# A change to a kernel

A Trainium2 kernel in raw Bass. Each change is traced through the code before it is run; then its result is given, and at the end why.

## The inputs

From the reference program:

~~~python
D_MODEL = 1024
BATCH = 1
SEQ = 128
DEPTH = 2
DEC_BATCH = 1
DEC_SEQ = 128
PAST_LEN = 128
GRID_W = 64
N_EVEN = (DEPTH + 1) // 2
N_ODD = DEPTH // 2
POOL_WINDOWS = (2, 4, 8, 16)
POOL_GROUPS = 4
POOL_GROUP_DIM = D_MODEL // 8
POOL_DIM = POOL_GROUPS * POOL_GROUP_DIM
HEAD_DIM = 64
N_Q_HEADS = (D_MODEL // 2) // HEAD_DIM
N_KV_HEADS = 2
Q_PER_KV = N_Q_HEADS // N_KV_HEADS
Q_DIM = N_Q_HEADS * HEAD_DIM
KV_DIM = N_KV_HEADS * HEAD_DIM
ATTN_WINDOW = 128
ATTN_BLOCK = 128
ATTN_SCALE = HEAD_DIM ** -0.5
ROPE_BASE = 10000.0
ROPE_AXIS_DIM = HEAD_DIM // 2
IN_AB = POOL_DIM + Q_DIM + 2 * KV_DIM
MIX_AB = POOL_DIM + Q_DIM
CONV_DIM = D_MODEL
CONV_WIDTH = 31
N_GROUPS = 4
EXPERTS_PER_GROUP = 4
N_EXPERTS = N_GROUPS * EXPERTS_PER_GROUP
TOP_K_IN_GROUP = 2
EXPERT_HIDDEN = D_MODEL // 2
EPS = 1e-6
NEG_BIG = -1e30
kernel_name = "hybrid_pool_swa_conformer_hmoe_dit_step"
~~~

The reference program's inputs, by name, type and shape:

~~~text
x_prompt: float32 [1, 128, 1024]
x_sample: float32 [1, 128, 1024]
cache_k: float32 [1, 1, 128, 2, 64]
cache_v: float32 [1, 1, 128, 2, 64]
c: float32 [1, 1024]
c_ctx: float32 [1024]
w_ada: float32 [2, 1024, 6144]
b_ada: float32 [2, 6144]
norm_mix_g: float32 [2, 1024]
norm_ffn_g: float32 [2, 1024]
w_in_ab: float32 [1, 1024, 1280]
pool_w: float32 [1, 4, 128, 128]
pool_scale: float32 [1, 512]
attn_sink: float32 [1, 8]
w_out_ab: float32 [1, 1024, 1024]
conv_w1: float32 [1, 1024, 2048]
conv_b1: float32 [1, 2048]
conv_dw: float32 [1, 31, 1024]
conv_dw_b: float32 [1, 1024]
conv_ln_g: float32 [1, 1024]
conv_ln_b: float32 [1, 1024]
conv_w2: float32 [1, 1024, 1024]
conv_b2: float32 [1, 1024]
router_grp: float32 [2, 1024, 4]
router_exp: float32 [2, 4, 1024, 4]
moe_w1: float32 [2, 16, 1024, 512]
moe_w3: float32 [2, 16, 1024, 512]
moe_w2: float32 [2, 16, 512, 1024]
final_g: float32 [1024]
~~~

## The kernel

This version passes the check below. Parts that the changes do not touch are left out, as marked.

~~~python
from contextlib import ExitStack
import numpy as np
import concourse.bass as bass
from concourse import mybir
P = 128
ALU = mybir.AluOpType
ACT = mybir.ActivationFunctionType
F32 = mybir.dt.float32
AX = mybir.AxisListType
D = 1024
DC = D // P
TG = 128
NT = 2 * TG
HD = 64
NH = 8
NE = 16
FF = 512
FC = FF // P
EPS = 1e-6
SCALE = HD ** -0.5
TAPS = 31
HALF = TAPS // 2
UL = TG + 2 * HALF
WINDOWS = (2, 4, 8, 16)
APAD = 8
AL = TG + 2 * APAD
PE_CHUNKS = (0, 7)
DVE_CHUNKS = ((1, 2, 3), (4, 5, 6))
UNROLL = 3
DIAGS = 16
BLOCK = 8
SLOTS = 6
PAIRS = NE // 2
CAP = 64
LIMITS = (CAP + 0.5, 2 * CAP + 0.5)
TW = 512
C_ID, C_ROT, C_COS, C_SIN, C_CNT, C_SEL, C_IOTA, C_UPPER = 0, 128, 256, 384, 512, 1024, 1026, 1154
C_W = 1282
V_NMIX, V_NFFN, V_FIN, V_CB1, V_DWB, V_LNG, V_LNB, V_CB2, V_PSC, V_CCTX, V_C = (
    0, 16, 32, 40, 56, 64, 72, 80, 88, 92, 100)
V_ROWS = 108
def ada_keys(l, *parts):
    return [("ada", l, 2 * p + h) for p in parts for h in range(2)]
ADA_NORM_0 = ada_keys(0, 0, 1)
ADA_PROJ_0 = ada_keys(0, 2, 3)
ADA_SOFTMAX_0 = ada_keys(0, 4)
ADA_ROUTE = (ada_keys(0, 5) + ada_keys(1, 0, 1), ada_keys(1, 5))
ADA_CONV = ada_keys(1, 2, 3, 4)
def weight_stream():
    moe = lambda l: [(k, l, 2 * i + u) for i in range(PAIRS) for k in ("w1", "w3", "w2") for u in range(2)]
    return (ADA_NORM_0 + [("in", 0, n) for n in range(3)] + ADA_PROJ_0 + ADA_SOFTMAX_0
            + [("out", 0, n) for n in range(2)] + ADA_ROUTE[0] + moe(0)
            + [("cw1", 1, n) for n in (0, 2, 1, 3)] + ADA_CONV
            + [("cw2", 1, n) for n in range(2)] + ADA_ROUTE[1] + moe(1))
STREAM = weight_stream()
ADA = {key: n for n, key in enumerate(k for k in STREAM if k[0] == "ada")}
TILE = {key: n for n, key in enumerate(STREAM)}
def backbone(nc, x_prompt, x_sample, cache_k, cache_v, c, c_ctx, w_ada, b_ada, norm_mix_g, norm_ffn_g,
# ... lines 59 to 61 left out
    with ExitStack() as ctx:
        def sb(name, shape, dt=F32):
            return ctx.enter_context(nc.sbuf_tensor(name, shape, dt))
        def sem(name):
            return ctx.enter_context(nc.semaphore(name))
        ps = ctx.enter_context(nc.psum_tensor("ps", [P, 8, 512], F32))
# ... lines 68 to 70 left out
        ps_norm = ps[:, 5, 0:NT]
# ... lines 72 to 75 left out
        ones = sb("ones", [P, P])
# ... lines 77 to 81 left out
        sq = sb("sq", [P, DC, NT])
        vec = sb("vec", [P, V_ROWS])
        bias = sb("bias", [P, 2, 48])
# ... lines 85 to 91 left out
        gain = sb("gain", [P, 2, 2, DC, 2])
# ... lines 93 to 123 left out
        upad = work[:, 0:DC * 2 * UL].rearrange("p (c g t) -> p c g t", c=DC, g=2)
# ... lines 125 to 172 left out
        mod_done = sem("mod_done")
# ... lines 174 to 177 left out
        mod_taken = sem("mod_taken")
        x_ready = [sem(f"x_ready{n}") for n in range(5)]
        sq_ready = [sem(f"sq_ready{n}") for n in range(5)]
        ss_done = [sem(f"ss_done{n}") for n in range(5)]
# ... lines 182 to 201 left out
        pooled_ready = sem("pooled_ready")
        pool_done = sem("pool_done")
        mix_ready = sem("mix_ready")
        glu_done = sem("glu_done")
        sig_ready = sem("sig_ready")
        u_ready = sem("u_ready")
        tap_done = sem("tap_done")
        conv_ready = sem("conv_ready")
        mean_done = sem("mean_done")
        mean_ready = sem("mean_ready")
        cent_ready = sem("cent_ready")
        csq_ready = sem("csq_ready")
        var_done = sem("var_done")
# ... lines 215 to 253 left out
        def wtile(key):
            w = ring[:, TILE[key] % SLOTS, :]
            return w.rearrange("p (k n) -> p k n", k=FC if key[0] == "w2" else DC)
        def landed(eng, key):
            n = TILE[key]
            eng.wait_ge(slot_full[n % SLOTS], 16 * (n // SLOTS + 1))
        def used(eng, key):
            eng.wait_ge(tiles_used, TILE[key] + 1)
        def product(eng, done, kind, l, k):
            if k % 4 < 2:
                eng.wait_ge(done, k // 4 + 1)
            else:
                used(eng, (kind, l, k // 4))
        SOURCE = {
# ... lines 268 to 273 left out
        LAST_IN = ("in", 0, 2)
        block = ctx.enter_context(nc.Block())
        @block.sync
        def _(sp):
            def load(key):
                n = TILE[key]
                src = SOURCE[key[0]](key[1], key[2])
                width = src.shape[1]
                dst = ring[:, n % SLOTS, 0:DC * width].rearrange("p (k n) -> p k n", k=DC)
                if n >= SLOTS:
                    sp.wait_ge(tiles_used, n - SLOTS + 1)
                sp.dma_start(dst, src.rearrange("(k p) n -> p k n", p=P)).then_inc(slot_full[n % SLOTS], 16)
            for g, x in enumerate((x_prompt, x_sample)):
                sp.dma_start(xtok[:, g, :], x[0]).then_inc(s_x, 16)
            sp.wait_ge(small_issued, 2)
            for key in STREAM[:TILE["w1", 0, 0]]:
                load(key)
            def load_experts(l):
                first = TILE["w1", l, 0]
                with sp.Fori(0, PAIRS) as i:
                    for j, w in enumerate((moe_w1, moe_w3, moe_w2)):
                        for u in range(2):
                            n = first + 2 * j + u
                            k = FC if j == 2 else DC
                            dst = ring[:, n % SLOTS, :].rearrange("p (k n) -> p k n", k=k)
                            src = w[l, bass.ds(i * 2 + u, 1)].rearrange("o (k p) n -> p (o k) n", p=P)
                            sp.wait_ge(tiles_used, i * 6 + (n - SLOTS + 1))
                            sp.dma_start(dst, src).then_inc(slot_full[n % SLOTS], 16)
            load_experts(0)
            for key in STREAM[TILE["w2", 0, NE - 1] + 1:TILE["w1", 1, 0]]:
                load(key)
            load_experts(1)
            for g, y in enumerate((y_prompt, y_sample)):
                sp.wait_ge(out_ready[g], 2)
                sp.dma_start(y[0], xtok[:, g, :]).then_inc(s_out, 16)
            sp.wait_ge(s_out, 64)
        @block.tensor
        def _(pe):
            def mm(out, lhsT, rhs, start=True, stop=True):
                return nc.tensor.matmul(out, lhsT, rhs, start=start, stop=stop, skip_group_check=True)
            def ada_rows(key):
                landed(pe, key)
                w = wtile(key)
                if ADA[key]:
                    pe.wait_ge(part_ready, ADA[key])
                for k in range(DC):
                    q = 32 * (k % 4)
                    last = mm(ps_part[q:q + 32, :], csil[:, k, :], w[:, k, :], k < 4, k >= 4)
                last.then_inc(tiles_used, 1)
            def ada_turn(key):
                n = ADA[key]
                pe.wait_ge(part_ready, n + 1)
                for m in range(4):
                    last = mm(ps_ada[:, 4 * key[2] + m, :], part[:, n % 2, m * P:(m + 1) * P], sel)
                last.then_inc(mod_done, 1)
            def ada(keys):
                for j, key in enumerate(keys):
                    ada_rows(key)
                    if j:
                        ada_turn(keys[j - 1])
                ada_turn(keys[-1])
            def column_sums(dst, src, ready, count, done):
                for k in range(DC):
                    pe.wait_ge(ready, count(k))
                    last = mm(dst, ones[:, :], src[:, k, :], k == 0, k == DC - 1)
                last.then_inc(done, 1)
            def norm_sums(n):
                column_sums(ps_norm, sq, sq_ready[n], lambda k: k + 1, ss_done[n])
            pe.wait_ge(s_cst, 16)
            pe.wait_ge(s_x, 32)
            for k in range(DC):
                for g in range(2):
                    last = nc.tensor.transpose(psx[:, k, g * TG:(g + 1) * TG], xtok[:, g, k * P:(k + 1) * P],
                                               ident)
# ... lines 348 to 359 left out
            pe.wait_ge(s_fill, 2)
            mm(ps[:, 4, 256:256 + NH], ones[0:1, :],
               sinkrow[0:1, :].rearrange("o (i r) -> o r i", r=2)).then_inc(s_vt, 1)
            pe.wait_ge(s_csil, 1)
            pe.wait_ge(s_prep, 1)
            norm_sums(0)
            ada(ADA_NORM_0)
            def project(key, out, ready=None):
                landed(pe, key)
                w = wtile(key)
                for m in range(4):
                    for k in range(DC):
                        if ready is not None and m == 0:
                            pe.wait_ge(ready, k + 1)
                        last = mm(out(m), w[:, k, m * P:(m + 1) * P], hT[:, k, :], k == 0, k == DC - 1)
                last.then_inc(tiles_used, 1)
            project(("in", 0, 0), lambda m: psx[:, m, :], h_ready[0])
            project(("in", 0, 1), lambda m: psx[:, 4 + m, :])
            landed(pe, LAST_IN)
            w = ring[:, TILE[LAST_IN] % SLOTS, 0:DC * 2 * P].rearrange("p (k n) -> p k n", k=DC)
# ... lines 380 to 395 left out
            for r in range(2):
                lo, hi = 64 * r, 64 * r + 64
                for i in range(4):
                    kv = (2 * i + r) // 4
                    mm(ps[:, r, i * P:(i + 1) * P], qT[lo:hi, i, 0:TG], kT[lo:hi, int(kv != r), 0:TG])
            nc_last = None
            for r in range(2):
                lo, hi = 64 * r, 64 * r + 64
                for i in range(4):
                    kv = (2 * i + r) // 4
                    at = (i % 2) * 2 * P
                    b = 2 + 2 * r + i // 2
                    mm(ps[:, b, at:at + P], qT[lo:hi, i, TG:NT], kT[lo:hi, int(kv != r), TG:NT])
                    nc_last = mm(ps[:, b, at + P:at + 2 * P], qT[lo:hi, i, TG:NT], ckT[lo:hi, int(kv != r), :])
            nc_last.then_inc(scores_done, 1)
            pe.wait_ge(mod_taken, 2)
            ada(ADA_SOFTMAX_0)
            for n in range(24):
                if n % 8 == 0:
                    pe.wait_ge(probs_ready, n // 8 + 1)
                last = nc.tensor.transpose(ps[:, n // 4, (n % 4) * P:(n % 4 + 1) * P], probs[:, n, :], ident)
                if n % 4 == 3:
# ... lines 418 to 433 left out
            for n in range(2):
# ... lines 435 to 437 left out
                for m in range(4):
                    for k in range(DC):
                        last = mm(psx[:, 4 * n + m, :], w[:, k, m * P:(m + 1) * P], mixT[:, k, :],
                                  k == 0, k == DC - 1)
                    if m == 1:
                        last.then_inc(y_done[0], 1)
                last.then_inc(tiles_used, 1)
            norm_sums(1)
            def moe(l, n):
                for k in range(DC):
                    pe.wait_ge(h_ready[n], k + 1)
                    for g in range(2):
                        last = mm(ps_logit[:, g, 0:20], hT[:, k, g * TG:(g + 1) * TG],
                                  wr[:, l, k, :], k == 0, k == DC - 1)
                last.then_inc(route_done, 1)
                for g in range(2):
                    for k in range(DC):
                        last = nc.tensor.transpose(ps[:, 2 * g + k // 4, (k % 4) * P:(k % 4 + 1) * P],
                                                   hT[:, k, g * TG:(g + 1) * TG], ident)
                        if k % 4 == 3:
                            last.then_inc(htok_done, 1)
                pe.wait_ge(mod_taken, (3, 6)[l])
                ada(ADA_ROUTE[l])
                pe.wait_ge(mask_ready, l + 1)
                mm(ps_rank[:, 0, :], upper, mask[:, 0, :])
                mm(ps_rank[:, 1, :], upper, mask[:, 1, :], True, False)
                mm(ps_rank[:, 1, :], ones[:, :], mask[:, 0, :], False, True)
                mm(ps_rank[:, 2, :], ones[:, :], mask[:, 0, :], True, False)
                mm(ps_rank[:, 2, :], ones[:, :], mask[:, 1, :], False, True).then_inc(rank_done, 1)
                pe.wait_ge(htok_ready, 4 * l + 4)
                for b in range(4):
                    mm(ps[:, b, :], zrow[0:1, 0:P], zrow[0:1, :])
                pe.wait_ge(gate_ready, l + 1)
                first = TILE["w1", l, 0]
                tiles = [first + j for j in range(6)]
                w1, w3, w2 = ([ring[:, tiles[2 * j + u] % SLOTS, :].rearrange("p (k n) -> p k n", k=k)
                               for u in range(2)] for j, k in ((0, DC), (1, DC), (2, FC)))
                with pe.Fori(0, PAIRS) as i:
                    n = i + l * PAIRS
                    def tile_landed(j):
                        pe.wait_ge(slot_full[tiles[j] % SLOTS], i * 16 + 16 * (tiles[j] // SLOTS + 1))
                    way = pe.value_load(path[0:1, bass.ds(i, 1)], min_val=0, max_val=2)
                    def compact(r, last_round):
                        pe.wait_ge(pick_ready[r], n + (l + 1 if r == 0 else 1))
                        for g in range(2):
                            last = nc.tensor.transpose(ps[:, 7, g * TG:(g + 1) * TG], pick_gate[:, g, :], ident)
# ... lines 484 to 546 left out
                    with pe.Else():
# ... lines 548 to 552 left out
                        with pe.Else():
                            pe.wait_ge(gdiag_ready, n + 1)
                            mm(ps[:, 4, :], ones[:, :], gate_diag).then_inc(gatebc_done, 1)
                            pe.wait_ge(gatebc_ready, n + 1)
                            for u in range(2):
# ... lines 558 to 584 left out
            for h in range(2):
                for half, j in ((0, 0), (1, 2)):
# ... lines 587 to 589 left out
                    for m in range(4):
                        b = (4 * h + m) % 6
                        if half == 0 and 4 * h + m >= 6:
                            pe.wait_ge(u_ready, 4 * h + m - 5)
                        for k in range(DC):
                            if h == 0 and half == 0 and m == 0:
                                pe.wait_ge(h_ready[2], k + 1)
                            last = mm(ps[:, b, half * NT:(half + 1) * NT], w[:, k, m * P:(m + 1) * P],
                                      hT[:, k, :], k == 0, k == DC - 1)
                        if half and m < 3:
                            last.then_inc(glu_done, 1)
                    last.then_inc(tiles_used, 1)
            pe.wait_ge(mod_taken, 5)
            for n in range(len(PE_CHUNKS) * (TAPS + 1)):
                j, t = divmod(n, TAPS + 1)
                k = PE_CHUNKS[j]
                if t == 0:
                    pe.wait_ge(u_ready, max(k + 1, 4))
                pe.wait_ge(diag_ready, n + 1)
                rows = upad[:, k, :, t:t + TG] if t < TAPS else ones[:, 0:1].unsqueeze(2).to_broadcast([P, 2, TG])
                last = mm(ps[:, 2 + j, 0:NT], diag[:, n % DIAGS, :], rows, t == 0, t == TAPS)
                last.then_inc(diag_used if t < TAPS else dconv_done, 1)
                b = n // BLOCK
                if n % BLOCK == BLOCK - 1 and b <= len(ADA_CONV):
# ... lines 614 to 617 left out
            pe.wait_ge(conv_ready, 1)
            pe.wait_ge(dconv_ready, len(PE_CHUNKS))
            column_sums(ps[:, 5, 0:NT], conv, conv_ready, lambda k: 1, mean_done)
            column_sums(ps[:, 4, 0:NT], sq, csq_ready, lambda k: k + 1, var_done)
            for n in range(2):
# ... lines 623 to 627 left out
                        if n == 0 and m == 0:
                            pe.wait_ge(cs_ready, k + 1)
                        last = mm(psx[:, 4 * n + m, :], w[:, k, m * P:(m + 1) * P], hT[:, k, :],
                                  k == 0, k == DC - 1)
                    if m == 1:
                        last.then_inc(y_done[2], 1)
                last.then_inc(tiles_used, 1)
            norm_sums(3)
            moe(1, 3)
            norm_sums(4)
            pe.wait_ge(hpre_ready[4], DC)
            for g in range(2):
                for k in range(DC):
                    last = nc.tensor.transpose(ps[:, 2 * g + k // 4, (k % 4) * P:(k % 4 + 1) * P],
# ... lines 642 to 644 left out
        def _(act):
            def vrow(at, src):
                n = src.shape[0] // P
                act.dma_start(rows_v[at:at + n, :], src.rearrange("(r p) -> r p", p=P)).then_inc(s_rows, 16)
# ... lines 649 to 661 left out
            act.dma_start(sinkrow[:, :], attn_sink).then_inc(s_rows, 16)
            act.sem_inc(small_issued, 1)
            act.wait_ge(s_vec, 1)
            act.wait_ge(s_fill, 1)
            nc.scalar.activation(csil[:, :, 0:2].rearrange("p k g -> p g k"), vec[:, V_CCTX:V_CCTX + 2 * DC].rearrange("p (g k) -> p g k", g=2),
                                 ACT.Silu).then_inc(s_csil, 1)
            def norm_act(n, shift, meanwhile=None):
                for k in range(DC):
                    act.wait_ge(x_ready[n], k + 1)
                    nc.scalar.activation(sq[:, k, :], xT[:, k, :], ACT.Square).then_inc(sq_ready[n], 1)
                act.wait_ge(ss_done[n], 1)
                nc.scalar.activation(root[:, :], ps_norm, ACT.Sqrt, bias=eps[:, 0:1],
                                     scale=1.0 / D).then_inc(root_ready[n], 1)
                if meanwhile is not None:
                    meanwhile()
                if shift is None:
                    return
                for k in range(DC):
                    act.wait_ge(hpre_ready[n], k + 1)
                    for g in range(2):
                        last = nc.scalar.activation(hT[:, k, g * TG:(g + 1) * TG], hT[:, k, g * TG:(g + 1) * TG],
                                                    ACT.Identity, bias=mod[:, shift[0], shift[1] + k, g:g + 1])
                    last.then_inc(h_ready[n], 1)
            def take_part(keys):
                for key in keys:
                    n = ADA[key]
                    used(act, key)
                    if n >= 2:
                        act.wait_ge(mod_done, n - 1)
                    nc.scalar.activation(part[:, n % 2, :], ps_part, ACT.Copy).then_inc(part_ready, 1)
            act.wait_ge(s_fill, 2)
# ... lines 693 to 715 left out
            nc.scalar.activation(esink[:, :, :], esink[:, :, :], ACT.Exp).then_inc(exp_ready, 1)
            take_part(ADA_SOFTMAX_0)
            for b in (1, 3, 5):
                act.wait_ge(pt_done, b + 1)
                nc.scalar.activation(probsT[:, 4 * b:4 * b + 4, :], ps[:, b, :], ACT.Copy).then_inc(pt_ready, 1)
            act.wait_ge(pv_done, 1)
            nc.scalar.activation(mixT[:, 4:8, :], psx[:, 0:4, :], ACT.Copy).then_inc(mix_ready, 1)
            norm_act(1, (0, 24))
            def moe_act(l):
                for b in range(4):
                    act.wait_ge(htok_done, 4 * l + b + 1)
                    nc.scalar.activation(htok[:, b // 2, (b % 2) * 512:(b % 2 + 1) * 512], ps[:, b, :],
                                         ACT.Copy).then_inc(htok_ready, 1)
                take_part(ADA_ROUTE[l])
                act.wait_ge(gexp_in, l + 1)
                nc.scalar.activation(rs[:, 2:4, :], rs[:, 0:2, :], ACT.Exp).then_inc(gexp_out, 1)
                nc.scalar.activation(rg[:, 1], rg[:, 0], ACT.Exp).then_inc(gexp_out, 1)
                act.wait_ge(gate_ready, l + 1)
                first = TILE["w1", l, 0]
                with act.Fori(0, PAIRS) as i:
                    n = i + l * PAIRS
                    way = act.value_load(path[0:1, bass.ds(i, 1)], min_val=0, max_val=2)
                    def compact(r, last_round):
                        act.wait_ge(gather_done[r], n * 2 + 1)
                        nc.scalar.activation(hsel[:, 0:4, :], ps[:, 4, :].rearrange("p (k j) -> p k j", k=4),
                                             ACT.Copy).then_inc(hsel_lo[r], 1)
                        act.wait_ge(hid_done[r], n * 2 + 1)
                        nc.scalar.activation(sil, ps[:, 6, :], ACT.Silu).then_inc(sil_ready[r], 1)
                        act.wait_ge(turn_done[r], n * 2 + 1)
                        nc.scalar.activation(hidT[:, 0:2, :], ps[:, 6, 0:2 * P].rearrange("p (f j) -> p f j", f=2),
                                             ACT.Copy).then_inc(hidT_lo[r], 1)
                        act.wait_ge(ysel_done[r], n * 2 + 1)
                        nc.scalar.activation(ysel[:, 0:512], ps[:, 4, :], ACT.Copy).then_inc(ysel_lo[r], 1)
                    with act.If(way == 0):
                        compact(0, True)
                        act.sem_inc(hsel_lo[1], 1)
                        act.sem_inc(sil_ready[1], 1)
                        act.sem_inc(hidT_lo[1], 1)
                        act.sem_inc(ysel_lo[1], 1)
                        act.sem_inc(dense_sil_ready, 2 * FC)
                    with act.Else():
                        with act.If(way == 1):
                            compact(0, False)
                            compact(1, True)
                            act.sem_inc(dense_sil_ready, 2 * FC)
                        with act.Else():
                            for u in range(2):
                                for m in range(FC):
                                    act.wait_ge(dense_done, n * 2 * FC + (FC * u + m + 1))
                                    if u:
                                        act.wait_ge(dense_act_ready, n * 2 * FC + (m + 1))
                                    nc.scalar.activation(dense_sil[:, m, :], ps[:, 4 + m, 0:NT],
                                                         ACT.Silu).then_inc(dense_sil_ready, 1)
                            for r in range(2):
                                act.sem_inc(hsel_lo[r], 1)
                                act.sem_inc(sil_ready[r], 1)
                                act.sem_inc(hidT_lo[r], 1)
                                act.sem_inc(ysel_lo[r], 1)
            moe_act(0)
            norm_act(2, (1, 0))
            def sigmoids(a, b):
                for m in range(a, b):
                    if m % 4 == 3:
                        used(act, ("cw1", 1, 2 + m // 4))
                    else:
                        act.wait_ge(glu_done, 3 * (m // 4) + m % 4 + 1)
                    nc.scalar.activation(sq[:, m, :], ps[:, m % 6, NT:2 * NT], ACT.Sigmoid,
                                         bias=vec[:, V_CB1 + DC + m:V_CB1 + DC + m + 1]).then_inc(sig_ready, 1)
            def diagonals(b):
                for n in range(b * BLOCK, (b + 1) * BLOCK):
                    j, t = divmod(n, TAPS + 1)
                    k = PE_CHUNKS[j]
                    if n >= DIAGS:
                        before = n - DIAGS
                        if before % (TAPS + 1) == TAPS:
                            act.wait_ge(dconv_done, before // (TAPS + 1) + 1)
                        else:
                            act.wait_ge(diag_used, before - before // (TAPS + 1) + 1)
                    tap = dw[:, k, t:t + 1] if t < TAPS else vec[:, V_DWB + k:V_DWB + k + 1]
                    nc.scalar.activation(diag[:, n % DIAGS, :], ident, ACT.Copy, scale=tap).then_inc(diag_ready, 1)
            blocks = len(PE_CHUNKS) * (TAPS + 1) // BLOCK
            sigmoids(0, 4)
            diagonals(0)
# ... lines 799 to 810 left out
            for k in range(DC):
                act.wait_ge(cent_ready, k + 1)
                nc.scalar.activation(sq[:, k, :], conv[:, k, :], ACT.Square).then_inc(csq_ready, 1)
            act.wait_ge(var_done, 1)
            nc.scalar.activation(root[:, :], ps[:, 4, 0:NT], ACT.Sqrt, bias=eps[:, 0:1],
                                 scale=1.0 / D).then_inc(croot_ready, 1)
            for k in range(DC):
                act.wait_ge(cn_ready, k + 1)
                nc.scalar.activation(hT[:, k, :], conv[:, k, :], ACT.Silu, bias=vec[:, V_LNB + k:V_LNB + k + 1],
                                     scale=vec[:, V_LNG + k:V_LNG + k + 1]).then_inc(cs_ready, 1)
            for k in range(DC):
                product(act, y_done[2], "cw2", 1, k)
                nc.scalar.activation(sq[:, k, :], psx[:, k, :], ACT.Identity,
                                     bias=vec[:, V_CB2 + k:V_CB2 + k + 1]).then_inc(yb_ready, 1)
            norm_act(3, (1, 24))
            moe_act(1)
            norm_act(4, None)
            for g in range(2):
                act.wait_ge(out_t, g + 1)
                nc.scalar.activation(xtok[:, g, 0:512], ps[:, 2 * g, :], ACT.Copy).then_inc(out_ready[g], 1)
        @block.gpsimd
        def _(pool):
            def vrow(at, src):
                n = src.shape[0] // P
                pool.dma_start(rows_v[at:at + n, :], src.rearrange("(r p) -> r p", p=P)).then_inc(s_rows_conv, 16)
            vrow(V_CB1, conv_b1[0])
            vrow(V_DWB, conv_dw_b[0])
            vrow(V_LNG, conv_ln_g[0])
            vrow(V_LNB, conv_ln_b[0])
            vrow(V_CB2, conv_b2[0])
            vrow(V_PSC, pool_scale[0])
            pool.dma_start(rows_dw[:, :], conv_dw[0]).then_inc(s_rows_conv, 16)
            pool.dma_start(cktok[:, :], cache_k[0, 0].rearrange("t h d -> t (h d)")).then_inc(s_kv, 16)
            pool.dma_start(cvtok[:, :], cache_v[0, 0].rearrange("t h d -> t (h d)")).then_inc(s_kv, 16)
            pool.dma_start(poolw[:, :, :], pool_w[0].rearrange("g c d -> c g d")).then_inc(s_kv, 16)
            pool.sem_inc(small_issued, 1)
            nc.gpsimd.memset(csil[:, :, :], 0.0).then_inc(s_fill, 1)
            nc.gpsimd.memset(ones[:, :], 1.0)
            nc.gpsimd.memset(eps[:, :], EPS)
            nc.gpsimd.memset(gate[:, :, :], 0.0)
            nc.gpsimd.memset(slot[:, :, :], -1.0)
            nc.gpsimd.memset(zrow[:, :], 0.0).then_inc(s_fill, 1)
            nc.gpsimd.memset(apad[:, :, :, :], 0.0).then_inc(s_fill, 1)
            pool.wait_ge(a_ready, 1)
            src, at = apad, 0
            for n in range(4):
                step = 1 << n
                length = AL - 2 * step + 1
                dst = asum[:, n % 2]
                nc.gpsimd.tensor_tensor(dst[:, n:4, :, 0:length], src[:, n:4, :, 0:length],
                                        src[:, n:4, :, step:step + length], ALU.add).then_inc(s_pool, 1)
                pool.wait_ge(s_pool, 3 * n + 1)
                lo = APAD - WINDOWS[n] // 2
                nc.gpsimd.tensor_tensor(mean4[:, :, :], dst[:, n, :, lo:lo + TG],
                                        icnt[:, n:n + 1, :].to_broadcast([P, 2, TG]), ALU.mult).then_inc(s_pool, 1)
                pool.wait_ge(s_pool, 3 * n + 2)
                last = nc.gpsimd.tensor_tensor(apad[:, n, :, APAD:APAD + TG], mean4[:, :, :],
                                               apad[:, n, :, APAD:APAD + TG], ALU.subtract).then_inc(s_pool, 1)
                pool.wait_ge(s_pool, 3 * n + 3)
                src = dst
            pool.sem_inc(pooled_ready, 1)
        @block.vector
        def _(dve):
            chain = [0]
            V = nc.vector
            def link(ins):
                chain[0] += 1
                ins.then_inc(s_dve, 1)
                dve.wait_ge(s_dve, chain[0])
            def take_mod(l, p0, p1):
                dve.wait_ge(mod_done, ADA["ada", l, 2 * p1 - 1] + 1)
                a, b = 8 * p0, 8 * p1
                link(V.tensor_tensor(mod[:, l, a:b, :], ps_ada[:, a:b, :],
                                     bias[:, l, a:b].unsqueeze(2).to_broadcast([P, b - a, 2]), ALU.add))
                for which, p, v in ((0, 1, V_NMIX), (1, 4, V_NFFN)):
                    if p0 <= p < p1:
                        g = vec[:, v + DC * l:v + DC * (l + 1)].unsqueeze(2).to_broadcast([P, DC, 2])
                        link(V.scalar_tensor_tensor(out=gain[:, l, which], in0=mod[:, l, 8 * p:8 * p + 8, :],
                                                    scalar=1.0, in1=g, op0=ALU.add, op1=ALU.mult))
                dve.sem_inc(mod_taken, 1)
            def norm_dve(n, g_of):
                dve.wait_ge(root_ready[n], 1)
                link(V.reciprocal(rstd[:, :], root[:, :]))
                for k in range(DC):
                    for g in range(2):
                        t = slice(g * TG, (g + 1) * TG)
                        last = V.scalar_tensor_tensor(out=hT[:, k, t], in0=xT[:, k, t], scalar=g_of(k, g),
                                                      in1=rstd[:, t], op0=ALU.mult, op1=ALU.mult)
                    last.then_inc(hpre_ready[n], 1)
            def residual(n, y, l, part, ready):
                for k in range(DC):
                    ready(k)
                    for g in range(2):
                        t = slice(g * TG, (g + 1) * TG)
                        last = V.scalar_tensor_tensor(out=xT[:, k, t], in0=y[:, k, t],
                                                      scalar=mod[:, l, 8 * part + k, g:g + 1],
                                                      in1=xT[:, k, t], op0=ALU.mult, op1=ALU.add)
                    last.then_inc(x_ready[n], 1)
# ... lines 909 to 911 left out
            dve.wait_ge(s_vt, 1)
            V.tensor_copy(vec[:, :], ps[:, 4, 0:V_ROWS]).then_inc(s_vec, 1)
            V.tensor_copy(bias[:, :, :], ps[:, 4, 128:224].rearrange("p (l m) -> p l m", l=2))
            V.tensor_copy(dw[:, :, :], ps[:, 5, 0:DC * TAPS].rearrange("p (c t) -> p c t", c=DC))
            V.tensor_copy(sink[:, :], ps[:, 4, 256:256 + NH])
            pr = ps[:, 6, 0:320].rearrange("p (e r) -> p e r", e=4)
            for l in range(2):
                for g in range(4):
                    V.tensor_copy(wr[:, l, :, 4 * g:4 * g + 4],
                                  pr[:, :, 32 * l + 8 * g:32 * l + 8 * g + 8].rearrange("p e c -> p c e"))
                last = V.tensor_copy(wr[:, l, :, 16:20], pr[:, :, 64 + 8 * l:72 + 8 * l].rearrange("p e c -> p c e"))
            last.then_inc(s_prep, 1)
            dve.wait_ge(s_prep, 1)
            take_mod(0, 0, 2)
            norm_dve(0, lambda k, g: gain[:, 0, 0, k, g:g + 1])
            dve.wait_ge(qkv_done, 1)
            V.tensor_copy(qT, psx[:, 4:8, :]).then_inc(qraw_ready, 1)
            V.tensor_copy(kT[:, 0, :], ps[:, 4, 0:NT])
            V.tensor_copy(vlat[:, :], ps[:, 4, NT:NT + P])
            V.tensor_copy(ckT[:, 0, :], ps[:, 4, NT + P:NT + 2 * P]).then_inc(qraw_ready, 1)
            dve.wait_ge(qraw_ready, 2)
# ... lines 933 to 950 left out
            link(V.scalar_tensor_tensor(out=nmax[:, :, :], in0=smax[:, :, :], scalar=SCALE,
                                        in1=sink[:, :].unsqueeze(1).to_broadcast([P, 2, NH]),
                                        op0=ALU.mult, op1=ALU.max))
            V.tensor_scalar(nmax[:, :, :], nmax[:, :, :], -1.0, None, ALU.mult).then_inc(nmax_ready, 1)
            dve.wait_ge(nmax_ready, 1)
            V.tensor_tensor(esink[:, :, :], nmax[:, :, :], sink[:, :].unsqueeze(1).to_broadcast([P, 2, NH]),
# ... lines 957 to 980 left out
            def first_match(out, eq, a, b):
                link(V.tensor_copy(a, eq))
                link(V.tensor_tensor(a[:, :, 1:4], eq[:, :, 1:4], eq[:, :, 0:3], ALU.add))
                link(V.tensor_copy(b, a))
                link(V.tensor_tensor(b[:, :, 2:4], a[:, :, 2:4], a[:, :, 0:2], ALU.add))
                link(V.scalar_tensor_tensor(out=out, in0=b, scalar=1.0, in1=eq, op0=ALU.is_equal, op1=ALU.mult))
            def wide(v, n=4):
                return v.unsqueeze(2).to_broadcast([P, 2, n])
            def route(l):
# ... lines 990 to 1020 left out
                link(V.tensor_tensor(rs[:, 10], rs[:, 3], t0, ALU.mult))
                link(V.tensor_tensor(rg[:, 7], rg[:, 7], wide(rs[:, 9]), ALU.mult))
                link(V.tensor_tensor(rg[:, 9], rg[:, 9], wide(rs[:, 10]), ALU.mult))
                link(V.tensor_tensor(rg[:, 10], rg[:, 7], rg[:, 9], ALU.add))
                link(V.tensor_tensor(gate[:, :, 0:NE].rearrange("p g (a e) -> p g a e", a=4), sel,
                                     rg[:, 10].unsqueeze(2).to_broadcast([P, 2, 4, 4]), ALU.mult))
                dve.wait_ge(mod_done, ADA[ADA_ROUTE[l][-1]] + 1)
                if l == 0:
                    take_mod(0, 5, 6)
                    take_mod(1, 0, 2)
                else:
                    take_mod(1, 5, 6)
                dve.wait_ge(rank_done, l + 1)
                link(V.scalar_tensor_tensor(out=slot[:, :, 0:NE], in0=ps_rank[:, 0:2, :], scalar=1.0,
                                            in1=mask[:, :, :], op0=ALU.add, op1=ALU.mult))
                V.tensor_scalar(slot[:, :, 0:NE], slot[:, :, 0:NE], -1.0, None, ALU.add)
                link(V.tensor_reduce(crowd[:, :], ps_rank[:, 2, :].rearrange("p (i u) -> p i u", u=2), AX.X, ALU.max))
                link(V.tensor_scalar(over[:, :], crowd[:, :], LIMITS[1], None, ALU.is_gt))
                V.scalar_tensor_tensor(out=path[:, :], in0=crowd[:, :], scalar=LIMITS[0], in1=over[:, :],
                                       op0=ALU.is_gt, op1=ALU.add).then_inc(gate_ready, 1)
                dve.wait_ge(gate_ready, l + 1)
            def choose(l, i, later, r):
                shape = [P, 2, 2, CAP]
                e = slice(0, 2) if i is None else bass.ds(i * 2 + 2 * later, 2)
                V.tensor_tensor(pick.rearrange("p g (u j) -> p g u j", u=2),
                                iota[:, r * CAP:(r + 1) * CAP].unsqueeze(1).unsqueeze(1).to_broadcast(shape),
                                slot[:, :, e].unsqueeze(3).to_broadcast(shape), ALU.is_equal).then_inc(picked[r], 1)
                base = l * (PAIRS + 1) + later if r == 0 else l * PAIRS
                dve.wait_ge(picked[r], base + 1 if i is None else i + (base + 1))
                V.tensor_tensor(pick_gate.rearrange("p g (u j) -> p g u j", u=2),
                                pick.rearrange("p g (u j) -> p g u j", u=2),
                                gate[:, :, e].unsqueeze(3).to_broadcast(shape), ALU.mult).then_inc(pick_ready[r], 1)
            def experts(l):
                first = TILE["w1", l, 0]
                choose(l, None, 0, 0)
                with dve.Fori(0, PAIRS) as i:
                    n = i + l * PAIRS
                    way = dve.value_load(path[0:1, bass.ds(i, 1)], min_val=0, max_val=2)
                    def compact(r, last_round):
                        dve.wait_ge(spread_done[r], n + 1)
                        V.tensor_copy(spread, ps[:, 7, 0:NT]).then_inc(spread_ready[r], 1)
                        dve.wait_ge(gather_done[r], n * 2 + 2)
# ... lines 1063 to 1135 left out
            def glu(m):
                dve.wait_ge(sig_ready, m + 1)
                V.scalar_tensor_tensor(out=upad[:, m, :, HALF:HALF + TG],
                                       in0=ps[:, m % 6, 0:NT].rearrange("p (g t) -> p g t", g=2),
                                       scalar=vec[:, V_CB1 + m:V_CB1 + m + 1],
                                       in1=sq[:, m, :].rearrange("p (g t) -> p g t", g=2),
                                       op0=ALU.add, op1=ALU.mult).then_inc(u_ready, 1)
            def convolve(r):
                chunks = DVE_CHUNKS[r]
                base, n = TAPS * len(chunks) * r, len(chunks)
                dve.wait_ge(u_ready, chunks[-1] + 1)
                for k in chunks:
                    V.tensor_scalar(cv[k], upad[:, k, :, 0:TG], dw[:, k, 0:1], vec[:, V_DWB + k:V_DWB + k + 1],
                                    ALU.mult, ALU.add).then_inc(tap_done, 1)
                with dve.Fori(0, (TAPS - 1) // UNROLL) as i:
                    for s in range(UNROLL):
                        tap = i * UNROLL + (s + 1)
                        for j, k in enumerate(chunks):
                            dve.wait_ge(tap_done, i * (UNROLL * n) + (base + s * n + j + 1))
                            V.scalar_tensor_tensor(out=cv[k], in0=upad[:, k, :, bass.ds(tap, TG)],
                                                   scalar=dw[:, k, bass.ds(tap, 1)], in1=cv[k],
                                                   op0=ALU.mult, op1=ALU.add).then_inc(tap_done, 1)
                dve.wait_ge(tap_done, base + TAPS * n)
            for m in range(4):
                glu(m)
            convolve(0)
            for m in range(4, DC):
                glu(m)
            convolve(1)
            dve.sem_inc(conv_ready, 1)
            take_mod(1, 2, 5)
            dve.wait_ge(mean_ready, 1)
            for k in range(DC):
                V.tensor_tensor(conv[:, k, :], conv[:, k, :], mean[:, :], ALU.subtract).then_inc(cent_ready, 1)
            dve.wait_ge(croot_ready, 1)
            link(V.reciprocal(rstd[:, :], root[:, :]))
            for k in range(DC):
                V.tensor_tensor(conv[:, k, :], conv[:, k, :], rstd[:, :], ALU.mult).then_inc(cn_ready, 1)
            residual(3, sq, 1, 2, lambda k: dve.wait_ge(yb_ready, k + 1))
            norm_dve(3, lambda k, g: gain[:, 1, 1, k, g:g + 1])
            route(1)
            experts(1)
# ... lines 1178 to 1208 left out
INPUTS = ("x_prompt", "x_sample", "cache_k", "cache_v", "c", "c_ctx", "w_ada", "b_ada", "norm_mix_g",
# ... lines 1210 to 1212 left out
OUTPUTS = (("y_prompt", (1, TG, D)), ("y_sample", (1, TG, D)), ("state_k", (1, 1, TG, 2, HD)),
           ("state_v", (1, 1, TG, 2, HD)))
def kernel(**inputs):
# ... lines 1216 to 1219 left out
    for name in INPUTS:
        a = np.ascontiguousarray(inputs[name])
        arrays[f"in_{name}"] = a
        args.append(nc.dram_tensor(f"in_{name}", a.shape, mybir.dt.from_np(a.dtype), kind="ExternalInput").ap())
    arrays["in_shape_consts"] = shape_constants()
    args.append(nc.dram_tensor("in_shape_consts", (P, C_W), F32, kind="ExternalInput").ap())
    for name, shape in OUTPUTS:
        args.append(nc.dram_tensor(f"out_{name}", shape, F32, kind="ExternalOutput").ap())
# ... lines 1228 to 1231 left out
~~~

## The check

Each version is built for the chip and then run in the instruction-level simulator with its race detector on. The run must end, and the outputs must be finite and agree with the reference within bounds. A version can fail by a data race, a semaphore race, a deadlock, NaN or inf, wrong values, a read of memory that it has not written, or a refusal by the build. The simulator fills memory that was never written with NaN and refuses most reads of bytes that still belong to an earlier tile.

## Change 1, to the kernel above

~~~diff
--- before.py
+++ after.py
@@ -24,8 +24,8 @@
 WINDOWS = (2, 4, 8, 16)
 APAD = 8
 AL = TG + 2 * APAD
-PE_CHUNKS = (0, 7)
-DVE_CHUNKS = ((1, 2, 3), (4, 5, 6))
+PE_CHUNKS = (6, 7)
+DVE_CHUNKS = ((0, 1), (2, 3), (4, 5))
 UNROLL = 3
 DIAGS = 16
 BLOCK = 8
@@ -41,7 +41,7 @@
 V_ROWS = 108
 def ada_keys(l, *parts):
     return [("ada", l, 2 * p + h) for p in parts for h in range(2)]
-ADA_NORM_0 = ada_keys(0, 0, 1)
+ADA_NORM_0 = ada_keys(0, 1, 0)
 ADA_PROJ_0 = ada_keys(0, 2, 3)
 ADA_SOFTMAX_0 = ada_keys(0, 4)
 ADA_ROUTE = (ada_keys(0, 5) + ada_keys(1, 0, 1), ada_keys(1, 5))
@@ -337,8 +337,14 @@
                     pe.wait_ge(ready, count(k))
                     last = mm(dst, ones[:, :], src[:, k, :], k == 0, k == DC - 1)
                 last.then_inc(done, 1)
-            def norm_sums(n):
-                column_sums(ps_norm, sq, sq_ready[n], lambda k: k + 1, ss_done[n])
+            def norm_sum(n, k):
+                pe.wait_ge(sq_ready[n], k + 1)
+                last = mm(ps_norm, ones[:, :], sq[:, k, :], k == 0, k == DC - 1)
+                if k == DC - 1:
+                    last.then_inc(ss_done[n], 1)
+            def norm_sums(n, start=0):
+                for k in range(start, DC):
+                    norm_sum(n, k)
             pe.wait_ge(s_cst, 16)
             pe.wait_ge(s_x, 32)
             for k in range(DC):
@@ -363,7 +369,9 @@
             pe.wait_ge(s_csil, 1)
             pe.wait_ge(s_prep, 1)
             norm_sums(0)
-            ada(ADA_NORM_0)
+            ada(ADA_NORM_0[:2])
+            pe.wait_ge(mod_taken, 1)
+            ada(ADA_NORM_0[2:])
             def project(key, out, ready=None):
                 landed(pe, key)
                 w = wtile(key)
@@ -408,7 +416,7 @@
                     mm(ps[:, b, at:at + P], qT[lo:hi, i, TG:NT], kT[lo:hi, int(kv != r), TG:NT])
                     nc_last = mm(ps[:, b, at + P:at + 2 * P], qT[lo:hi, i, TG:NT], ckT[lo:hi, int(kv != r), :])
             nc_last.then_inc(scores_done, 1)
-            pe.wait_ge(mod_taken, 2)
+            pe.wait_ge(mod_taken, 3)
             ada(ADA_SOFTMAX_0)
             for n in range(24):
                 if n % 8 == 0:
@@ -441,8 +449,11 @@
                                   k == 0, k == DC - 1)
                     if m == 1:
                         last.then_inc(y_done[0], 1)
+                    if 4 * n + m == DC - 2:
+                        for k in range(DC // 2):
+                            norm_sum(1, k)
                 last.then_inc(tiles_used, 1)
-            norm_sums(1)
+            norm_sums(1, DC // 2)
             def moe(l, n):
                 for k in range(DC):
                     pe.wait_ge(h_ready[n], k + 1)
@@ -456,18 +467,19 @@
                                                    hT[:, k, g * TG:(g + 1) * TG], ident)
                         if k % 4 == 3:
                             last.then_inc(htok_done, 1)
-                pe.wait_ge(mod_taken, (3, 6)[l])
-                ada(ADA_ROUTE[l])
                 pe.wait_ge(mask_ready, l + 1)
                 mm(ps_rank[:, 0, :], upper, mask[:, 0, :])
                 mm(ps_rank[:, 1, :], upper, mask[:, 1, :], True, False)
                 mm(ps_rank[:, 1, :], ones[:, :], mask[:, 0, :], False, True)
                 mm(ps_rank[:, 2, :], ones[:, :], mask[:, 0, :], True, False)
                 mm(ps_rank[:, 2, :], ones[:, :], mask[:, 1, :], False, True).then_inc(rank_done, 1)
+                pe.wait_ge(mod_taken, (4, 7)[l])
+                ada(ADA_ROUTE[l])
                 pe.wait_ge(htok_ready, 4 * l + 4)
                 for b in range(4):
                     mm(ps[:, b, :], zrow[0:1, 0:P], zrow[0:1, :])
                 pe.wait_ge(gate_ready, l + 1)
+                pe.wait_ge(mod_taken, (6, 8)[l])
                 first = TILE["w1", l, 0]
                 tiles = [first + j for j in range(6)]
                 w1, w3, w2 = ([ring[:, tiles[2 * j + u] % SLOTS, :].rearrange("p (k n) -> p k n", k=k)
@@ -599,7 +611,7 @@
                         if half and m < 3:
                             last.then_inc(glu_done, 1)
                     last.then_inc(tiles_used, 1)
-            pe.wait_ge(mod_taken, 5)
+            pe.wait_ge(mod_taken, 6)
             for n in range(len(PE_CHUNKS) * (TAPS + 1)):
                 j, t = divmod(n, TAPS + 1)
                 k = PE_CHUNKS[j]
@@ -631,8 +643,11 @@
                                   k == 0, k == DC - 1)
                     if m == 1:
                         last.then_inc(y_done[2], 1)
+                    if 4 * n + m == DC - 2:
+                        for k in range(DC // 2):
+                            norm_sum(3, k)
                 last.then_inc(tiles_used, 1)
-            norm_sums(3)
+            norm_sums(3, DC // 2)
             moe(1, 3)
             norm_sums(4)
             pe.wait_ge(hpre_ready[4], DC)
@@ -676,6 +691,8 @@
                     meanwhile()
                 if shift is None:
                     return
+                if n == 0:
+                    act.wait_ge(mod_taken, 2)
                 for k in range(DC):
                     act.wait_ge(hpre_ready[n], k + 1)
                     for g in range(2):
@@ -726,10 +743,10 @@
                     act.wait_ge(htok_done, 4 * l + b + 1)
                     nc.scalar.activation(htok[:, b // 2, (b % 2) * 512:(b % 2 + 1) * 512], ps[:, b, :],
                                          ACT.Copy).then_inc(htok_ready, 1)
-                take_part(ADA_ROUTE[l])
                 act.wait_ge(gexp_in, l + 1)
                 nc.scalar.activation(rs[:, 2:4, :], rs[:, 0:2, :], ACT.Exp).then_inc(gexp_out, 1)
                 nc.scalar.activation(rg[:, 1], rg[:, 0], ACT.Exp).then_inc(gexp_out, 1)
+                take_part(ADA_ROUTE[l])
                 act.wait_ge(gate_ready, l + 1)
                 first = TILE["w1", l, 0]
                 with act.Fori(0, PAIRS) as i:
@@ -888,9 +905,13 @@
                         link(V.scalar_tensor_tensor(out=gain[:, l, which], in0=mod[:, l, 8 * p:8 * p + 8, :],
                                                     scalar=1.0, in1=g, op0=ALU.add, op1=ALU.mult))
                 dve.sem_inc(mod_taken, 1)
-            def norm_dve(n, g_of):
+            def norm_root(n):
                 dve.wait_ge(root_ready[n], 1)
                 link(V.reciprocal(rstd[:, :], root[:, :]))
+            def norm_dve(n, g_of):
+                norm_root(n)
+                norm_rows(n, g_of)
+            def norm_rows(n, g_of):
                 for k in range(DC):
                     for g in range(2):
                         t = slice(g * TG, (g + 1) * TG)
@@ -922,8 +943,10 @@
                 last = V.tensor_copy(wr[:, l, :, 16:20], pr[:, :, 64 + 8 * l:72 + 8 * l].rearrange("p e c -> p c e"))
             last.then_inc(s_prep, 1)
             dve.wait_ge(s_prep, 1)
-            take_mod(0, 0, 2)
-            norm_dve(0, lambda k, g: gain[:, 0, 0, k, g:g + 1])
+            norm_root(0)
+            take_mod(0, 1, 2)
+            norm_rows(0, lambda k, g: gain[:, 0, 0, k, g:g + 1])
+            take_mod(0, 0, 1)
             dve.wait_ge(qkv_done, 1)
             V.tensor_copy(qT, psx[:, 4:8, :]).then_inc(qraw_ready, 1)
             V.tensor_copy(kT[:, 0, :], ps[:, 4, 0:NT])
@@ -1024,12 +1047,6 @@
                 link(V.tensor_tensor(rg[:, 10], rg[:, 7], rg[:, 9], ALU.add))
                 link(V.tensor_tensor(gate[:, :, 0:NE].rearrange("p g (a e) -> p g a e", a=4), sel,
                                      rg[:, 10].unsqueeze(2).to_broadcast([P, 2, 4, 4]), ALU.mult))
-                dve.wait_ge(mod_done, ADA[ADA_ROUTE[l][-1]] + 1)
-                if l == 0:
-                    take_mod(0, 5, 6)
-                    take_mod(1, 0, 2)
-                else:
-                    take_mod(1, 5, 6)
                 dve.wait_ge(rank_done, l + 1)
                 link(V.scalar_tensor_tensor(out=slot[:, :, 0:NE], in0=ps_rank[:, 0:2, :], scalar=1.0,
                                             in1=mask[:, :, :], op0=ALU.add, op1=ALU.mult))
@@ -1053,6 +1070,12 @@
             def experts(l):
                 first = TILE["w1", l, 0]
                 choose(l, None, 0, 0)
+                dve.wait_ge(mod_done, ADA[ADA_ROUTE[l][-1]] + 1)
+                if l == 0:
+                    take_mod(0, 5, 6)
+                    take_mod(1, 0, 2)
+                else:
+                    take_mod(1, 5, 6)
                 with dve.Fori(0, PAIRS) as i:
                     n = i + l * PAIRS
                     way = dve.value_load(path[0:1, bass.ds(i, 1)], min_val=0, max_val=2)
@@ -1159,9 +1182,10 @@
             for m in range(4):
                 glu(m)
             convolve(0)
+            convolve(1)
             for m in range(4, DC):
                 glu(m)
-            convolve(1)
+            convolve(2)
             dve.sem_inc(conv_ready, 1)
             take_mod(1, 2, 5)
             dve.wait_ge(mean_ready, 1)
~~~

### Trace

1. The hunks, in order.
- PE_CHUNKS becomes (6, 7) and DVE_CHUNKS three pairs: cv, dw, diag, banks 2 and 3, tap_done, u_ready.
- ADA_NORM_0 puts part 1 before part 0: ring tile order, ADA indices.
- column_sums for norms is split into norm_sum and norm_sums with a start: bank 5, sq_ready, ss_done.
- PE splits ada(ADA_NORM_0) around mod_taken 1; the softmax wait goes from 2 to 3.
- The "out" loop gets four norm_sum(1, k) calls before its last product.
- moe on PE: rank matmuls precede ada, mod_taken waits are (4, 7) and (6, 8).
- The conv wait on mod_taken goes from 5 to 6.
- The "cw2" loop gets four norm_sum(3, k) calls before its last product.
- ACT: norm_act(0) waits mod_taken 2; take_part moves after the two Exps.
- DVE: norm_dve is split; take_mod calls are split or moved; three convolve calls.

2. Tap counts. len(chunks) is 2 for each r, so base is 0, 62, 124. Inner waits for r=0, i=0: s=0 gives 1, 2; s=1 gives 3, 4; s=2 gives 5, 6. At i=5, s=0 they are 31, 32; at i=9, s=2 they are 59, 60. The final wait is 62, equal to 2 initial plus 60 loop increments. r=1 starts at wait 63, after 62 earlier increments plus its first. `dve.wait_ge(u_ready, chunks[-1] + 1)` gives 2, 4, 6, and glu(4) and glu(5) precede convolve(2). The counts agree.

3. Do conv banks collide? GLU chunk m uses bank m % 6, so chunks 6 and 7 use banks 0 and 1. PE accumulates chunk 6 in bank 2 after u_ready 7 and chunk 7 in bank 3 after u_ready 8. Banks 2 and 3 were read by glu(2) and glu(3). No collision. PE no longer starts taps before sigmoid 6; where ACT calls the later sigmoids relative to the later diagonals is left out, so nothing is concluded there.

4. Modulation order at the start. ADA indices: (0,2)=0, (0,3)=1, (0,0)=2, (0,1)=3. take_mod(0,1,2) waits mod_done 2; take_mod(0,0,1) waits 4. PE: rows 0, rows 1, turns 0 and 1, then mod_taken 1. DVE norm_root(0) needs root_ready[0], whose Sqrt needs ss_done[0], and norm_sums(0) is ahead of ada on PE. ACT must take parts 2 and 3 before mod_taken 2 can come. The call is left out, but its old place had to be after the squares and before h_ready, as `meanwhile()` is. No cycle shows.

5. Can a later ada overwrite ps_ada before take_mod(0,0,1) has read it? `project(("in", 0, 0), ..., h_ready[0])` waits on ACT's h_ready, and ACT has waited `act.wait_ge(mod_taken, 2)`. PE is therefore behind the second read before ADA_PROJ_0. That closes it.

6. mod_taken totals: 1 and 2 at the norm, 3 and 4 from the two left-out takes that the old waits 2 and 3 imply, 5 and 6 in experts(0), 7 after convolution, 8 in experts(1). The waits 3, 4, 6, 6, 7, 8 match this sequence.

7. Rank before ada. DVE now reads ps_rank while PE may run ada_rows and ada_turn. Is the bank shared? The view definitions are left out. In the old order PE could write ps_rank while DVE's take_mod read ps_ada, both being free after mod_done with mask_ready already given, so those two sit in different banks. The bank of ps_part against ps_rank is not printed. ACT's Exps no longer wait behind take_part, and gate_ready does not need mod_done now, so no cycle arises from the move.

8. norm_sum(1, k) in the "out" loop. At n=1, m=2 PE waits sq_ready[1] ≥ 1..4. ACT enters norm_act(1) directly after the mixT copy and squares row k on x_ready[1]. The residual on DVE is partly left out; with product() its rows 0 and 1 need y_done[0] ≥ 1 and rows 2 and 3 need the tile ("out", 0, 0), all signalled before m=2 of n=1. Writes go to bank 5, not to the psx banks DVE reads. norm_sum's `last` is its own local name, so the loop's `last` still names product 7. This insertion can progress.

9. norm_sum(3, k) in the "cw2" loop. Does the same reasoning hold? PE at n=1, m=2 has 4*1+2 = 6 = DC - 2, so it executes `pe.wait_ge(sq_ready[3], 1)` before product 7 and before the `last.then_inc(tiles_used, 1)` of tile ("cw2", 1, 1).
sq_ready[3] is incremented only in norm_act(3). Before it, ACT runs:
`for k in range(DC): product(act, y_done[2], "cw2", 1, k)` with the Identity into sq and yb_ready.
Trips: k=0, 1 wait y_done[2] ≥ 1, given at n=0, m=1. k=2, 3 wait used(("cw2", 1, 0)), given at the end of n=0. k=4, 5 wait y_done[2] ≥ 2, given at n=1, m=1. k=6 has k % 4 = 2, so `used(eng, (kind, l, k // 4))` waits for tiles_used ≥ TILE["cw2", 1, 1] + 1.

10. Can that wait be met otherwise? tiles_used is incremented by PE as each tile is consumed, and its increment for ("cw2", 1, 1) stands after m=3 of n=1. PE stops at m=2, one product earlier. ACT stops at k=6, so it never reaches norm_act(3)'s `ACT.Square` with `then_inc(sq_ready[n], 1)`. PE waits for ACT and ACT waits for PE. DVE can do residual rows 0 to 5 on yb_ready 6, giving x_ready[3] = 6, but it increments neither missing semaphore. The Trainium skill (PSUM Partial Sum Buffer) describes the ScalarE queue as strict FIFO, so the squares cannot pass the blocked Identity. The cycle holds on every schedule.

11. Contrast with step 8: there the residual is on DVE and ACT has no eight-row bias pass ahead of its squares; here sq itself carries the biased products, filled completely by ACT first.

12. Weighing. The cycle in the second out projection of the convolution layer is certain from printed lines. Two places remain open, the ACT order of sigmoids against diagonals (also a hang if bad) and the bank of ps_rank against ps_part (a race if shared), and neither is shown to fail. The forecast is a deadlock: PE held on sq_ready[3] and ACT held on tiles_used.

Verdict before the run: it deadlocks (chance of passing: 2 in 100).

### Result

The version deadlocked.

~~~text
DeadlockException: Deadlock detected!
simulate(): machine quiescent with 64 timeline(s) still parked — deadlock:
  core 0 I-1926: parked on SemWait { wait: SyncWait { sync_type: semaphore, id: 135, ant_name: Some("sq_ready3"), wait_mode: sem_ge_imm, wait_value: Some(1), wait_reg: None }, receive_overhead_ns: 29 }
  core 0 I-202: parked on SemWait { wait: SyncWait { sync_type: semaphore, id: 106, ant_name: Some("tiles_used"), wait_mode: sem_ge_reg, wait_value: None, wait_reg: Some("SP_tmp_199") }, receive_overhead_ns: 0 }
  core 0 I-3232: parked on SemWait { wait: SyncWait { sync_type: semaphore, id: 106, ant_name: Some("tiles_used"), wait_mode: sem_ge_imm, wait_value: Some(81), wait_reg: None }, receive_overhead_ns: 8 }
[cut]
~~~

## Trying a fix

Steps 9 and 10 found it: I-1926 is PE on `sq_ready3` ≥ 1, I-3232 ACT on `tiles_used` ≥ 81, since TILE["cw2", 1, 1] is 80; the message is cut. ACT must square rows 0 to 3 before biasing row 6, which keeps PE's early sums.

~~~diff
--- before.py
+++ after.py
@@ -681,8 +681,10 @@
             nc.scalar.activation(csil[:, :, 0:2].rearrange("p k g -> p g k"), vec[:, V_CCTX:V_CCTX + 2 * DC].rearrange("p (g k) -> p g k", g=2),
                                  ACT.Silu).then_inc(s_csil, 1)
-            def norm_act(n, shift, meanwhile=None):
-                for k in range(DC):
+            def squares(n, a, b):
+                for k in range(a, b):
                     act.wait_ge(x_ready[n], k + 1)
                     nc.scalar.activation(sq[:, k, :], xT[:, k, :], ACT.Square).then_inc(sq_ready[n], 1)
+            def norm_act(n, shift, meanwhile=None, start=0):
+                squares(n, start, DC)
                 act.wait_ge(ss_done[n], 1)
                 nc.scalar.activation(root[:, :], ps_norm, ACT.Sqrt, bias=eps[:, 0:1],
@@ -837,8 +839,10 @@
                                      scale=vec[:, V_LNG + k:V_LNG + k + 1]).then_inc(cs_ready, 1)
             for k in range(DC):
+                if k == DC - 2:
+                    squares(3, 0, DC // 2)
                 product(act, y_done[2], "cw2", 1, k)
                 nc.scalar.activation(sq[:, k, :], psx[:, k, :], ACT.Identity,
                                      bias=vec[:, V_CB2 + k:V_CB2 + k + 1]).then_inc(yb_ready, 1)
-            norm_act(3, (1, 24))
+            norm_act(3, (1, 24), start=DC // 2)
             moe_act(1)
             norm_act(4, None)
~~~

Biases 0 to 5 need only signals given before PE's early sums. DVE then raises `x_ready[3]` to 4, ACT squares four rows, and PE reaches product 7 and releases tile 80. Each Square still waits until the residual has read its `sq` row, and the count still ends at 8. The remaining risk is a fault in the second expert layer that the hang hid; its printed counts agree, so passing is likely. Chance of passing: 89 in 100.

The patched version passed the check.

The passing run confirms that the cycle is gone and that the second expert layer also passes the check; the patched version was not run on a chip. The patch cures the fault. Each Square keeps its wait on the residual's read of its `sq` row. It gives up the unbroken bias pass: rows 6 and 7 now queue behind four squares. The PE loop is another place, at the cost of sum 3's early start.

## Why change 1 failed

The rule is in the code: each wait can be met only by an increment behind the other. Before the change `norm_sums(3)` stood after the "cw2" loop, so PE finished the last product and released its tile before it waited on `sq_ready[3]`. The semaphores and in-order queues are the chip's own, so a chip would hang too (not run).

The trace in hindsight. The forecast of a deadlock was right, and steps 9 and 10 decided it: they name both waits and the k=6 trip.

Step 6 places takes 3 and 4 in left-out lines. Step 7 infers banks with `ps_rank`, `ps_part` and `ps_ada` unprinted.

PE reached sq_ready[3], so the first open doubt, sigmoids against diagonals, did not hang. The patched version passed with the race detector on and went through `moe(1, 3)`, so the check found no race between `ps_rank` and `ps_part` in either expert layer. Their banks are still not printed.

To carry over. When a wait is moved ahead of an instruction that raises a semaphore, as `norm_sum` was, trace the engine that must satisfy it through every earlier wait in its own program, and likewise each engine on which those waits depend. Repeat this at each call site: for sum 1 the printed ACT code goes straight from the `mixT` copy to the squares, for sum 3 an eight-row bias pass stood in front.
